# A change to a kernel

A Trainium2 kernel in raw Bass. Each change is traced through the code before it is run; then its result is given, and at the end why.

## The inputs

From the reference program:

~~~python
D_MODEL = 1024
BATCH = 1
SEQ = 256
DEPTH = 2
CHUNK = 64
D_FF = 4096
LN_EPS = 1e-5
NORM_EPS = 1e-6
H_A = 4
DK_A = 128
DV_A = 128
CONV_K = 4
A_QK = H_A * DK_A
A_V = H_A * DV_A
H_B = 4
D_B = 128
B_PREV = 8
REL_CLIP = 128
B_W = H_B * D_B
H_C = 8
HKV_C = 2
G_C = H_C // HKV_C
D_C = 64
WINDOW = 128
C_PREV = WINDOW // CHUNK
C_Q = H_C * D_C
C_KV = HKV_C * D_C
N_BRANCH = 3
IN_SPLITS = (A_QK, A_QK, A_V, H_A, H_A, A_V, B_W, B_W, B_W, C_Q, C_KV, C_KV)
D_IN = sum(IN_SPLITS)
N_EVEN = (DEPTH + 1) // 2
N_ODD = DEPTH // 2
EPS = 1e-6
ROPE_THETA = 10000.0
D_FF_2 = -(-(8 * D_MODEL) // (3 * 256)) * 256
CONV_WIDTH = D_MODEL // 2
POOL_WIDTH = D_MODEL - CONV_WIDTH
POOL_WINDOWS = (2, 4, 8, 16)
POOL_GROUP = POOL_WIDTH // len(POOL_WINDOWS)
SHORT_CONV_K = 3
EVEN_IN = 3 * CONV_WIDTH + POOL_WIDTH
HEAD_DIM = 64
NSA_WIDTH = D_MODEL // 2
NSA_HEADS = NSA_WIDTH // HEAD_DIM
NSA_KV_GROUPS = 2
GROUP_SIZE = NSA_HEADS // NSA_KV_GROUPS
KV_WIDTH = NSA_KV_GROUPS * HEAD_DIM
def setup_inputs(seed=0):
    out = dict(first_inputs(seed))
    for name, value in second_inputs(seed + 1).items():
        if name != "x":
            out[name + "_2"] = value
    return out
def setup_inputs(seed=0):
    import zlib
    import numpy as np
    out = dict(_drawn_inputs(seed))
    spreads = {}
    factors = {'b_in': 8.0,
     'a_log': 3.249,
     'gdn_norm_g': 8.0,
     'rel_bias': 8.0,
     'sinks': 8.0,
     'b_gate': 8.0,
     'q_norm_2': 8.0,
     'k_norm_2': 8.0,
     'cmp_pos_2': 6.027,
     'conf_dw_b_2': 7.311,
     'conf_ln_g_2': 4.925,
     'conf_ln_b_2': 8.0}
    for name, (base, spread) in spreads.items():
        noise = np.random.default_rng([zlib.crc32(name.encode()), seed]).standard_normal(out[name].shape)
        drawn = base * np.exp(spread * noise) if base else spread * noise
        out[name] = jnp.asarray(drawn.astype(out[name].dtype))
    for name, factor in factors.items():
        out[name] = (out[name] * factor).astype(out[name].dtype)
    return out
~~~

## The kernel

This version passes the check below. Parts that the changes do not touch are left out, as marked.

~~~python
from contextlib import ExitStack
import numpy as np
import concourse.bass as bass
from concourse import mybir
ALU = mybir.AluOpType
ACT = mybir.ActivationFunctionType
AX = mybir.AxisListType.X
F = mybir.dt.float32
R = mybir.dt.float32r
P = 128
T = 256
SKIP = False
# ... lines 13 to 59 left out
    for at, table in ((C_CM1, seen.astype(np.float32)), (C_CMB, np.where(seen, 0.0, NEG)),
                      (C_COS, np.cos(ang)), (C_SIN, np.sin(ang))):
# ... lines 62 to 86 left out
    def put(self, eng, fn, args, kw, tokens, sig=True):
# ... lines 88 to 107 left out
def build(nc, a, out, stop=None):
    with ExitStack() as ctx:
# ... lines 110 to 115 left out
        CO = sb("CO", [P, NCONST])
# ... lines 117 to 125 left out
        ST = sb("ST", [P, 64])
        PS = ctx.enter_context(nc.psum_tensor("PS", [P, 8, 512], F))
# ... lines 128 to 133 left out
        def at(off, name, shape, dt=F):
            n = 4
            for s in shape[1:]:
                n *= s
            assert off + n <= room, (name, off + n, room)
            if name not in made:
                tile = nc.alloc_sbuf_tensor_at(name, shape, dt, offset=base + off)
                made[name] = tile[tuple(slice(None) for _ in shape)]
            return made[name]
# ... lines 143 to 147 left out
        def trace(units):
            q = Queues(sems, {"sp": nc.sync.dma_start, "pool": nc.gpsimd.dma_start, "act": nc.scalar.dma_start})
            V, S, G, E = nc.vector, nc.scalar, nc.gpsimd, nc.tensor
            def pe(fn, *args, w=None, sig=False, **kw):
                return q.put("pe", fn, args, kw, w, sig=sig)
            def act(fn, *args, w=None, **kw):
                return q.put("act", fn, args, kw, w)
            def dve(fn, *args, w=None, **kw):
                return q.put("dve", fn, args, kw, w)
            def pool(fn, *args, w=None, **kw):
                return q.put("pool", fn, args, kw, w)
            cm = {n: CO[:, k * P:(k + 1) * P] for k, n in enumerate(CMAT)}
            ident = cm["ident"]
# ... lines 161 to 202 left out
            def bank():
                return free_banks.pop(0)
            def drop(b, *tok):
                free_banks.append((b, list(tok)))
# ... lines 207 to 238 left out
            def run(gen):
                for _ in gen:
                    pass
# ... lines 242 to 263 left out
            vec = {}
            vn = 0
            vec_tok = []
# ... lines 267 to 377 left out
            def out_rows(w, nk, xh, xl, xt, scale, ln, order=None):
                sts = {0: [], 1: []}
                for half in range(2):
                    bks = [bank(), bank()]
                    yield from rows(w, nk, half * 512, [(0, 512, bks)], xh, xl, xt, order)
                    for t in range(2):
                        tok = residual(half, t, bks[t][0], scale, done[t])
                        sts[t].append(stats(half, t, tok) if ln else tok)
                        if half == 1 and ln:
                            ln_finish(t, sts[t])
                            turn(t)
                if ln:
                    gbt[0] = s["xh"][1]
                else:
                    for t in range(2):
                        s["x"][t] = sts[t][1]
                        s["xh"][t] = sts[t]
                        turn(t)
# ... lines 396 to 466 left out
            def softmax_rows(sv, nh, pv, k, scale, w, sink=None):
# ... lines 468 to 479 left out
                for h in range(nh):
                    t4 = act(S.activation, pv[:, h, :], sv[:, h, :], ACT.Exp, bias=n_[:, h:h + 1], scale=scale,
# ... lines 482 to 488 left out
            def block_attention(l, q_ap, k_ap, v_ap, qk_tok, v_tok, group, k, toh, tol, res, kind, extra):
# ... lines 490 to 521 left out
                for n, h in enumerate(hs):
                    for kt in range(t + 1):
                        i = len(idx)
                        idx[h, kt] = i
                        tok = pe(E.transpose, tv[:, i, :], pv[:, n, kt * P:kt * P + P], ident,
# ... lines 527 to 530 left out
                yield
# ... lines 532 to 549 left out
                yield
            def split_out(b, r, m, nt, t0, t, toh, tol, tok):
# ... lines 552 to 554 left out
                t2 = dve(V.tensor_tensor, lo, src, hi.bitcast(F), ALU.subtract, w=[t1, tok])
                drop(b, t1, t2)
                return [t1, t2]
            def pipeline(gens, fill, each):
                live = []
                gens = list(gens)
                while gens or live:
                    new = [gens.pop(0)] if gens else []
                    keep = []
                    for n, g in enumerate(new + live):
                        if n == len(new + live) - 1:
                            fill(each)
                        try:
                            next(g)
                            keep.append(g)
                        except StopIteration:
                            pass
                    live = [g for g in keep if g not in new] + new
            def dump(OH, w):
                hh = OH[stop[1]]
                for t in range(2):
                    s["x"][t] = pool(G.tensor_tensor, X[:, t, 0:512].rearrange("p (h n) -> p h n", h=4),
# ... lines 577 to 582 left out
            def mixer1(l):
                K = 1024
# ... lines 585 to 605 left out
                r2 = pool(G.tensor_copy, RBX[:, 0:64], bcast(RBX[:, 64:65], 4, 64), w=r1)
                r3 = pool(G.tensor_copy, RBX[:, 256:384], bcast(RBX[:, 255:256], 4, 128), w=r1)
# ... lines 608 to 612 left out
                pz = pool(G.memset, QP[:, :, 0:3], 0.0)
                w_in = a["w_in"][l]
                qk = []
                for part, c0 in enumerate((2056, 2568)):
                    bks = [bank() for _ in range(4)]
                    run(cols(w_in, c0, 4, bks, xtok))
                    key = ("qb", "kb")[part]
                    for j in range(4):
                        qk.append(dve(V.tensor_scalar, QK[:, 4 * part + j, :], PS[:, bks[j][0], 0:T],
                                      vec[key, l][:, j:j + 1], 128.0 ** -0.5 if part == 0 else 1.0,
                                      ALU.add, ALU.mult, w=[done["c", j], vec_tok]))
                        drop(bks[j][0], qk[-1])
                bks = [bank(), bank()]
                run(rows(w_in, 8, 3080, [(0, 512, bks)], XTH, XTL, xtok))
# ... lines 627 to 631 left out
                bks = [bank() for _ in range(4)]
                run(cols(w_in, 3592, 4, bks, xtok))
                qc = []
                for j in range(4):
                    qc.append(dve(V.tensor_scalar, QC[:, j, :], PS[:, bks[j][0], 0:T], vec["qc", l][:, j:j + 1],
                                  None, ALU.add, w=[done["c", j], vec_tok]))
# ... lines 638 to 651 left out
                k1_ = dve(V.tensor_scalar, KC[:, 0, :], PS[:, kb_[0], 0:T], vec["kc", l], None, ALU.add,
                          w=[tk, vec_tok])
# ... lines 654 to 660 left out
                pe(E.matmul, PS[0:64, b_, 0:T], ident[:, 64:128], KC[:, 0, :], start=True, stop=True, w=[k1_, bw, co])
                tk = pe(E.matmul, PS[64:128, b_, 0:T], ident[:, 0:64], KC[:, 0, :], start=True, stop=True, sig=True)
# ... lines 663 to 668 left out
                W_ = {n: at(2048 * k, f"g{n}", [P, 4, P]) for k, n in enumerate(TL)}
# ... lines 670 to 675 left out
                def decays():
                    zt = [ready["z", 0], ready["z", 1]]
                    tb = act(S.activation, s2["BE"], BA[:, :, 0:4], ACT.Exp, scale=-1.0, w=zt)
# ... lines 679 to 681 left out
                    t1 = dve(V.tensor_tensor, s2["T1"], BA[:, :, 4:8], heads(smv["dt_bias", l], 2), ALU.add, w=[zt, sm_tok])
# ... lines 683 to 695 left out
                    t4 = dve(V.tensor_scalar, sc["T1"], sc["T1"], 0.0, None, ALU.max, w=t3)
                    t4 = dve(V.scalar_tensor_tensor, out=sc["T1"], in0=sc["T2"], scalar=2.0, in1=sc["T1"],
                             op0=ALU.mult, op1=ALU.add, w=t4)
                    tg_ = dve(V.scalar_tensor_tensor, out=s2["GG"], in0=s2["T1"], scalar=-1.0, in1=heads(EA, 2),
                              op0=ALU.mult, op1=ALU.mult, w=[t4, te])
                    ready["g"], ready["beta"] = tg_, tb
                def z_gate():
                    for t in range(2):
                        z1 = act(S.activation, Z[:, t, :], Z[:, t, :], ACT.Silu, w=ready["z", t])
                        ready["z", t] = pool(G.tensor_tensor, Z[:, t, :].rearrange("p (h n) -> p h n", h=4),
# ... lines 706 to 708 left out
                def conv_silu(j):
                    cw = [vec["conv", l, k][:, j:j + 1] for k in range(4)]
                    tc = dve(V.tensor_scalar, QX[:, j, :], QP[:, j, 3:259], cw[3], None, ALU.mult,
                             w=[ready["q", j], pz, vec_tok])
# ... lines 713 to 721 left out
                def square(pr):
                    src = QX[:, 2 * pr:2 * pr + 2, :].rearrange("p a b -> p (a b)")
                    nb["sq", pr] = act(S.activation, (SS, VN)[pr % 2], src, ACT.Square,
                                       w=[qx[pr // 2], nb.get(("mm", pr - 2))])
# ... lines 726 to 735 left out
                def roots():
                    b, _ = nb["b"]
                    t1 = act(S.activation, NR, PS[:, b, 0:16], ACT.Sqrt, bias=epsc[1e-6], w=[nb["mm", 3], epst])
                    drop(b, t1)
                    nb["rn"] = dve(V.reciprocal, NR, NR, w=t1)
                def turned():
                    b, bw = bank()
                    t1 = pe(E.transpose, PS[0:16, b, 0:P], NR, ident, w=[nb["rn"], bw], sig=True)
                    nb["rt"] = act(S.activation, NT, PS[0:16, b, 0:P], ACT.Copy, w=t1)
                    drop(b, nb["rt"])
                def norm(pr):
                    src = QX[:, 2 * pr:2 * pr + 2, :].rearrange("p a b -> p (a b)")
                    b, bw = bank()
                    for jj in range(2):
                        for t in range(2):
                            c_ = 8 * t + 2 * pr + jj
                            o_ = (2 * jj + t) * P
                            t1 = pe(E.matmul, PS[:, b, o_:o_ + P], ident[0:16, c_:c_ + 1].to_broadcast([16, P]), NT,
# ... lines 754 to 762 left out
                todo = []
                z_in = []
                def inputs_a():
                    for part in (0, None, 1, 2):
                        if part is None:
                            bks, ob = [bank(), bank()], [bank(), bank()]
                            gen = rows(w_in, 8, 1536, [(0, 8, ob), (8, 512, bks)], XTH, XTL, xtok)
                            for n, _ in enumerate(gen):
                                if n % 2:
                                    yield
# ... lines 773 to 781 left out
                            todo.append(decays)
                            todo.append(z_gate)
                            continue
                        bks = [bank() for _ in range(4)]
                        yield from cols(w_in, 512 * part, 4, bks, xtok)
                        for j in range(4 * part, 4 * part + 4):
                            ready["q", j] = act(S.activation, QP[:, j, 3:259], PS[:, bks[j % 4][0], 0:T], ACT.Identity,
                                                bias=vec["qkv", l][:, j:j + 1], w=[done["c", j % 4], vec_tok])
                            drop(bks[j % 4][0], ready["q", j])
                            if part == 2:
                                todo.insert(2 * (j - 8), lambda j=j: conv_silu(j))
                            else:
                                todo.append(lambda j=j: conv_silu(j))
                        if part == 1:
                            todo.extend(norms())
                gen = inputs_a()
                state = {"gen": gen, "spent": False}
                def fill(n):
                    for _ in range(n):
                        if not state["spent"]:
                            try:
                                next(state["gen"])
                            except StopIteration:
                                state["spent"] = True
                        if todo:
                            todo.pop(0)()
# ... lines 808 to 823 left out
                pipeline(gens, fill, 1)
                while not state["spent"]:
                    fill(1)
# ... lines 827 to 837 left out
                def branch(i, th, tl, xt):
                    n, slot = bg[i]
                    wb = a[f"w_br_{i}"][l]
                    for half in range(2):
                        hs = slice(half * 512, half * 512 + 512)
                        g = [bank(), bank()]
                        yield from rows(a["w_gate"][l], 8, n * D + half * 512, [(0, 512, g)], XTH, XTL, xtok)
# ... lines 845 to 851 left out
                        yield from rows(wb, 4, half * 512, [(0, 512, y)], th, tl, xt)
                        for t in range(2):
# ... lines 854 to 857 left out
                            if i != "b":
                                t1 = pool(G.tensor_tensor, m, m, GT[t], ALU.add, w=t1)
# ... lines 860 to 865 left out
                def others():
                    yield from branch("b", *OH["b"], lambda kt, t: res["b"])
                    yield from branch("c", *OH["c"], lambda kt, t: res["c"])
                state["gen"], state["spent"] = others(), False
                while todo:
                    fill(1)
# ... lines 872 to 874 left out
                for t in range(2):
                    ts = slice(t * P, t * P + P)
                    h4 = slice(4 * t, 4 * t + 4)
                    tx = pool(G.tensor_copy, W_["GX"], over(sc["GG"][:, h4], P), w=[tg_, oa, qn])
# ... lines 879 to 883 left out
                    t4 = act(S.activation, sc["EG"][:, h4], PS[:, b, 0:4], ACT.Exp, w=[t2, t3])
                    t5 = act(S.activation, sc["ER"][:, h4], PS[:, b, 4:8], ACT.Exp, w=t2)
                    drop(b, t3, t4, t5)
                    t6 = dve(V.tensor_tensor, sc["RE"][:, h4], sc["BE"][:, h4], sc["EG"][:, h4], ALU.mult, w=[t4, tb])
# ... lines 888 to 896 left out
                    for h in range(4):
                        td = act(S.activation, W_["DD"][:, h, :], W_["DD"][:, h, :], ACT.Exp,
                                 bias=sc["GC"][:, 4 * t + h:4 * t + h + 1], w=[t8, t3])
# ... lines 900 to 903 left out
                    for h in range(4):
                        t1 = pe(E.transpose, kv[:, h, :], QX[:, 4 + h, ts], ident, w=[qn, bw1], sig=True)
                    for h in range(4):
                        t2 = pe(E.transpose, vv[:, h, :], QX[:, 8 + h, ts], ident, w=[qx, bw2], sig=True)
                    fill(1)
# ... lines 909 to 913 left out
                    t6_ = pool(G.tensor_tensor, W_["QDT"], QX[:, 0:4, ts], W_["EGR"], ALU.mult, w=[qn, t7])
# ... lines 915 to 924 left out
                    fill(1)
                    t3 = dve(V.tensor_tensor, W_["LL"], kk, W_["DD"], ALU.mult, w=[t1, td])
                    drop(b1, t3)
                    for h in range(4):
                        t4 = dve(V.scalar_tensor_tensor, out=W_["LL"][:, h, :], in0=W_["LL"][:, h, :],
# ... lines 930 to 937 left out
                    for h in range(4):
                        t1 = pe(E.transpose, lt[:, h, :], W_["LL"][:, h, :], ident, w=[t4, bw1], sig=True)
                    for h in range(4):
                        t2 = pe(E.transpose, av[:, h, :], W_["QKD"][:, h, :], ident, w=[t5, bw2], sig=True)
                    fill(1)
# ... lines 943 to 946 left out
                    t1 = dve(V.tensor_tensor, W_["BB"], W_["LL"], heads(cm["m1"], 4), ALU.mult, w=t4)
                    tB = dve(V.scalar_tensor_tensor, out=W_["BB"], in0=W_["BB"], scalar=-1.0, in1=heads(ident, 4),
                             op0=ALU.mult, op1=ALU.add, w=t1)
                    t2 = dve(V.tensor_tensor, W_["BT"], W_["LT"], heads(cm["t1"], 4), ALU.mult, w=tl_)
                    tT = dve(V.scalar_tensor_tensor, out=W_["BT"], in0=W_["BT"], scalar=-1.0, in1=heads(ident, 4),
                             op0=ALU.mult, op1=ALU.add, w=t2)
                    msr = [None, None]
                    for n, sz in enumerate((2, 4, 8, 16, 32)):
                        ms = W_[f"MS{n % 2}"]
                        t1 = pool(G.tensor_tensor, ms, W_["LT"], heads(cm[f"t{sz}"], 4), ALU.mult, w=[tl_, msr[n % 2]])
# ... lines 957 to 962 left out
                        fill(1)
                        t3 = act(S.activation, W_["PW"], pv, ACT.Copy, w=t2)
                        drop(b, t3)
                        if sz < 32:
                            b1, bw1 = bank()
                            p1 = PS[:, b1, :].rearrange("p (h n) -> p h n", h=4)
                            for h in range(4):
                                t4 = pe(E.matmul, p1[:, h, :], W_["BT"][:, h, :], W_["PW"][:, h, :], start=True,
# ... lines 971 to 976 left out
                        if sz < 32:
                            tB = dve(V.scalar_tensor_tensor, out=W_["BB"], in0=p1, scalar=-1.0, in1=W_["BB"],
                                     op0=ALU.mult, op1=ALU.add, w=t4)
# ... lines 980 to 983 left out
                        fill(1)
# ... lines 985 to 994 left out
                    fill(1)
# ... lines 996 to 1000 left out
                    for c in range(2):
# ... lines 1002 to 1004 left out
                        else:
# ... lines 1006 to 1009 left out
                            fill(1)
# ... lines 1011 to 1026 left out
                        if not (t == 1 and c == 1):
                            fill(1)
# ... lines 1029 to 1041 left out
                    t1 = act(S.activation, sc["Z1"][:, 0:4], sc["Z1"][:, 0:4], ACT.Sqrt, bias=epsc[1e-6],
# ... lines 1043 to 1047 left out
                    fill(1)
# ... lines 1049 to 1052 left out
                while not state["spent"]:
                    fill(1)
# ... lines 1055 to 1058 left out
                run(branch("a", *OH["a"], lambda kt, t: ready["o", kt, t]))
# ... lines 1060 to 1065 left out
                run(out_rows(a["w_out"][l], 8, XTH, XTL, lambda kt, t: mt[kt, t], 1.0, True))
            def rms_turn(t):
                HN = at(80 * 1024, "HN", [P, 2, D])
                o = 40 + 2 * t
                t1 = act(S.activation, HN[:, t, :], X[:, t, :], ACT.Square, accum_out=ST[:, o:o + 1], w=s["x"][t])
                t2 = power(ST[:, o + 1:o + 2], ST[:, o:o + 1], 1.0 / D, 1e-6, t1, epst)
                t3 = []
                for half in range(2):
                    hs = slice(half * 512, half * 512 + 512)
                    t3.append(dve(V.scalar_tensor_tensor, out=HN[:, t, hs], in0=X[:, t, hs],
                                  scalar=ST[:, o + 1:o + 2], in1=s["rg"][:, hs], op0=ALU.mult, op1=ALU.mult,
                                  w=[t1, t2, s["rgt"]]))
                for k, v in to_hl(lambda k: HN[:, t, k * P:k * P + P], 8, t, XTH, XTL, 0, *t3).items():
                    s["xt"][k, t] = v
                s["rgr"] = t3
            def split_sb(src, hi, lo, w):
                t1 = act(S.activation, hi, src, ACT.Copy, w=w)
                return [t1, dve(V.tensor_tensor, lo, src, hi.bitcast(F), ALU.subtract, w=[w, t1])]
            def mixer_even():
                K = 1024
# ... lines 1086 to 1092 left out
                PL = at(38 * K, "PL", [P, 4, T])
                YC = at(42 * K, "YC", [P, 4, T])
                PW_ = at(46 * K, "PW_", [P, 4, P])
                w = a["w_in_even_2"][0]
                pw = q.dma("pool", "ld1", PW_, a["pool_w_2"][0].rearrange("g c d -> c g d"))
                pads = [pool(G.memset, CV[:, :, 0:2], 0.0), pool(G.memset, VP[:, :, 0:16], 0.0),
                        pool(G.memset, S0[:, 0:16], 0.0), pool(G.memset, S1[:, 0:16], 0.0)]
                tk, yt, todo = {}, {}, []
                def pooled(g):
# ... lines 1102 to 1110 left out
                    t2 = dve(V.scalar_tensor_tensor, out=PL[:, g, 16:T], in0=cur[:, 32:16 + T], scalar=1.0 / win,
                             in1=VP[:, g, 32:16 + T], op0=ALU.mult, op1=ALU.subtract, w=t1)
                    t3 = dve(V.tensor_tensor, PL[:, g, 0:16], cur[:, 16:32], CO[:, c0:c0 + 16], ALU.mult, w=[t1, co])
                    tk["pl", g] = [t2, dve(V.tensor_tensor, PL[:, g, 0:16], PL[:, g, 0:16], VP[:, g, 16:32],
                                           ALU.subtract, w=t3)]
                def mixed(g):
                    b, bw = bank()
                    t4 = pe(E.matmul, PS[:, b, 0:T], PW_[:, g, :], PL[:, g, :], start=True, stop=True,
                            w=[pw, tk["pl", g], bw], sig=True)
                    sc_ = vec["pool_scale"][:, g:g + 1]
                    t5 = act(S.activation, YTH[:, 4 + g, :], PS[:, b, 0:T], ACT.Copy, scale=sc_, w=t4)
                    t6 = dve(V.scalar_tensor_tensor, out=YTL[:, 4 + g, :], in0=PS[:, b, 0:T], scalar=sc_,
                             in1=YTH[:, 4 + g, :].bitcast(F), op0=ALU.mult, op1=ALU.subtract, w=[t4, t5])
                    drop(b, t5, t6)
                    yt[4 + g] = [t5, t6]
                def convolved(j):
                    cw = [vec["conva", k][:, j:j + 1] for k in range(3)]
                    t1 = dve(V.tensor_scalar, YC[:, j, :], CV[:, j, 2:2 + T], cw[2], None, ALU.mult,
                             w=[tk[2, j], pads, vec_tok])
# ... lines 1130 to 1133 left out
                for part in (3, 1, 2, 0):
                    bks = [bank() for _ in range(4)]
                    for _ in cols(w, 512 * part, 4, bks, xtok):
                        for _ in range(2):
                            if todo:
                                todo.pop(0)()
                    for j in range(4):
# ... lines 1141 to 1153 left out
                        if part == 2:
                            todo.append(lambda j=j: convolved(j))
                        elif part == 3:
                            todo.append(lambda j=j: pooled(j))
                            if j:
                                todo.append(lambda j=j: mixed(j - 1))
                            if j == 3:
                                todo.append(lambda j=j: mixed(j))
                run(out_rows(a["w_out_even_2"][0], 8, YTH, YTL, lambda kt, t: yt[kt], 1.0, False, [4, 6, 0, 2]))
            def mixer_odd():
                K = 1024
                W1 = [at(16 * K * n, f"W1{n}", [P, 16, 256]) for n in range(2)]
                OTH, OTL = at(32 * K, "OTH", [P, 8, T], R), at(40 * K, "OTL", [P, 8, T], R)
                RT = [at(48 * K + 3584 * n, f"RT{n}", [P, 14, 64]) for n in range(2)]
                FB = [at((32 + 4 * n) * K, f"FB{n}", [P, 16, 2, 32]) for n in range(2)]
                RO = [at(56 * K + 3584 * n, f"RO{n}", [P, 14, 64]) for n in range(2)]
                TM = [at(int(63.5 * K) + 1792 * n, f"TM{n}", [P, 14, 32]) for n in range(2)]
                GH = at(40 * K, "GH", [P, 2, 2, 2, 4, 32])
                G1 = at(int(83.5 * K), "G1", [64, 2, 256])
                VV = at(int(67.5 * K), "VV", [P, 3, 2, P])
# ... lines 1174 to 1191 stand in the diff
                MS = SX[:, 304:336]
                w = a["w_in_odd_2"][0]
# ... lines 1194 to 1200 stand in the diff
                      pool(G.tensor_copy, NW[:, 10:12, :], heads(smv["k_norm"][:, 64:128], 2), w=sm_tok)]
                zc, zt, todo = [], {}, []
                def conv(k, j):
                    cw = vec["dw", k][:, j:j + 1]
                    if k == 0:
                        zt[j] = dve(V.tensor_scalar, ZA[:, j, :], ZC[:, j, 0:T], cw,
                                    vec["conf_b"][:, j:j + 1], ALU.mult, ALU.add, w=[zc, zp, vec_tok])
# ... lines 1208 to 1218 stand in the diff
                    return bks
                rt = {0: [], 1: []}
                vt = {0: [], 1: []}
                ro = {0: [], 1: []}
                bks = project(512, 512)
                for t in range(2):
                    pv = PS[:, bks[t][0], :].rearrange("p (x g d) -> p x g d", x=4, d=64)
                    t1 = act(S.activation, RT[t][:, 12:14, :], pv[:, 0], ACT.Copy, w=done[t])
                    t2 = act(S.activation, VV[:, 2, t, :], PS[:, bks[t][0], 128:256], ACT.Copy, w=done[t])
                    t3 = act(S.activation, RT[t][:, 8:10, :], pv[:, 2], ACT.Copy, w=done[t])
                    t4 = act(S.activation, VV[:, 0, t, :], PS[:, bks[t][0], 384:512], ACT.Copy, w=done[t])
                    drop(bks[t][0], t4)
                    rt[t] += [t1, t3]
                    vt[t] += [t2, t4]
# ... lines 1233 to 1244 left out
                def rotate(t, h0, h1, normed, *w):
# ... lines 1246 to 1250 left out
                    t1 = act(S.activation, ms, ms, ACT.Sqrt, bias=epsc[1e-6], scale=1.0 / 64, w=[t1, epst])
# ... lines 1252 to 1258 left out
                    t2 = pool(G.tensor_tensor, ta, x2, si_, ALU.mult, w=[t1, co, ro[0]])
                    t3 = dve(V.tensor_tensor, y1, x1, co_, ALU.mult, w=t1)
                    t5 = pool(G.tensor_tensor, tb, x1, si_, ALU.mult, w=[t1, ro[0]])
                    t4 = dve(V.tensor_tensor, y1, y1, ta, ALU.subtract, w=[t2, t3])
                    t6 = dve(V.tensor_tensor, y2, x2, co_, ALU.mult, w=t1)
                    t7 = dve(V.tensor_tensor, y2, y2, tb, ALU.add, w=[t5, t6])
                    ro[t] += [t4, t7]
                    return [t4, t7]
# ... lines 1267 to 1276 left out
                fm = [pool(G.memset, FB[n], 0.0, w=s["x"][1]) for n in range(2)]
                for t in range(2):
                    kd.append(pool(G.tensor_copy, KD2[:, t], RO[t][:, 8:12, :].unsqueeze(2).to_broadcast([P, 4, 2, 64]),
                                   w=ro[t]))
                for part, c0 in ((1, 1816), (0, 1304)):
                    bks = [bank() for _ in range(4)]
                    run(cols(w, c0, 4, bks, xtok))
                    for j in range(4):
                        src = PS[:, bks[j][0], 0:T]
                        if part == 1:
                            t1 = act(S.activation, SG_[:, j, :], src, ACT.Sigmoid, w=done["c", j])
                            sg = t1
                        else:
                            t1 = dve(V.tensor_tensor, ZC[:, j, 30:30 + T], src, SG_[:, j, :], ALU.mult,
# ... lines 1291 to 1300 stand in the diff
                                  ACT.Copy, w=done[t]))
                    drop(bks[t][0], rq[t])
                fb = []
                for n in range(2):
                    b, bw = bank()
                    for g in range(2):
                        t1 = pe(E.transpose, PS[:, b, g * P:g * P + P], PRS[:, n, g].rearrange("p b d -> p (b d)"),
                                ident, w=[rd[n], bw], sig=True)
                    base_ = PS[:, b, 0:256]
                    src = bass.AP(base_.tensor, base_.offset, [list(base_.ap[0]), [1, 16], [P, 2], [8, 15]])
                    po = vec["cmp_pos"][:, 16 * n:16 * n + 16].unsqueeze(2).unsqueeze(3).to_broadcast([P, 16, 2, 15])
                    t2 = dve(V.tensor_tensor, FB[n][:, :, :, 0:15], src, po, ALU.add, w=[t1, fm[n], vec_tok])
                    drop(b, t2)
                    fb.append(t2)
                g1 = []
                for n in range(2):
                    b, bw = bank()
                    for j in range(16):
                        t1 = pe(E.matmul, PS[0:64, b, 0:256], FB[n][:, j].rearrange("p g n -> p (g n)"),
# ... lines 1320 to 1325 stand in the diff
                def features(t, src, dst, wt):
                    b, bw = bank()
                    for k in range(4):
                        t1 = pe(E.transpose, PS[:, b, k * P:k * P + P], src(k), ident, w=[wt, bw], sig=True)
                    t2 = act(S.activation, dst[:, :, t * P:t * P + P], PS[:, b, :].rearrange("p (k n) -> p k n", k=4),
                             ACT.Copy, w=[t1, thid])
                    drop(b, t2)
                    qkt.append(t2)
                b, bw = bank()
                for n in range(2):
                    for m in range(2):
                        c0 = 64 * (2 * n + m)
                        t1 = pe(E.transpose, PS[:, b, c0:c0 + 64], G1[:, n, m * P:m * P + P], ident[0:64, 0:64],
                                w=[g1[n], bw], sig=True)
                gh = [act(S.activation, GH[:, n, m],
                          PS[:, b, 64 * (2 * n + m):64 * (2 * n + m) + 64].rearrange("p (g i) -> p g i", g=2)
                          .unsqueeze(2).to_broadcast([P, 2, 4, 32]), ACT.Copy, w=t1)
# ... lines 1343 to 1355 left out
                for i in range(4):
                    r = slice(32 * i, 32 * i + 32)
                    t2 = act(S.activation, VCB[r, i], PS[r, b, 128:256].rearrange("p (g d) -> p g d", g=2), ACT.Copy,
                             w=[t1, vz])
                    vcc.append(t2)
                kr = PS[:, b, 0:128].rearrange("p (g d) -> p g d", g=2)
                t3 = act(S.activation, KCN[:, :, 0, :], kr, ACT.Square, w=[t1, thid])
                ms = MS[:, 24:26]
                t3 = dve(V.tensor_reduce, ms, KCN[:, :, 0, :], AX, ALU.add, w=t3)
                t3 = act(S.activation, ms, ms, ACT.Sqrt, bias=epsc[1e-6], scale=1.0 / 64, w=[t3, epst])
                t3 = dve(V.reciprocal, ms, ms, w=t3)
                t4 = dve(V.tensor_tensor, KCN[:, :, 0, :], kr, over(ms, 64), ALU.mult, w=[t3, t1])
                drop(b, t2, t4)
                t4 = dve(V.tensor_tensor, KCN[:, :, 0, :], KCN[:, :, 0, :], heads(smv["k_norm"][:, 128:192], 2),
                         ALU.mult, w=[t4, sm_tok])
                t4 = dve(V.tensor_copy, KCN[:, :, 1, :], KCN[:, :, 0, :], w=t4)
                b, bw = bank()
                for g in range(2):
                    t1 = pe(E.transpose, PS[:, b, g * P:g * P + P], KCN[:, g].rearrange("p c d -> p (c d)"), ident,
                            w=[t4, bw], sig=True)
# ... lines 1376 to 1382 left out
                def compressed(n, t, par):
                    PCM = PCMS[n % 2]
# ... lines 1385 to 1390 left out
                    t2 = dve(V.tensor_tensor, PCM, sv, heads(CO[:, C_CMB + 32 * t:C_CMB + 32 * t + 32], 4), ALU.add,
                             w=[t1, pcr.get(n - 2), ro[0], ro[1], co])
# ... lines 1393 to 1396 left out
                    for i in range(4):
                        t4 = act(S.activation, PCM[:, i, :], PCM[:, i, :], ACT.Exp, bias=m_[:, i:i + 1], scale=0.125, w=t3)
                    yield
                    t4 = dve(V.tensor_tensor, PCM, PCM, heads(CO[:, C_CM1 + 32 * t:C_CM1 + 32 * t + 32], 4), ALU.mult, w=t4)
                    t5 = dve(V.tensor_reduce, su, PCM, AX, ALU.add, w=t4)
# ... lines 1402 to 1406 left out
                    t6 = pe(E.transpose, PS[:, b, 0:P], PCM.rearrange("p h n -> p (h n)"), ident, w=[t5, bw], sig=True)
                    t7 = act(S.activation, PTC[:, n, :], PS[:, b, 0:P], ACT.Copy, w=t6)
# ... lines 1409 to 1411 left out
                    yield
                ot = {0: [], 1: []}
                def item(t, hs, k):
# ... lines 1415 to 1420 left out
                    for x in range(2):
# ... lines 1422 to 1424 left out
                        for n, h in enumerate(hs):
# ... lines 1426 to 1429 left out
                            t1 = pe(E.matmul, o_[:, t * P:t * P + P], ident, cm["causal"], start=False, stop=True,
# ... lines 1431 to 1447 left out
                    yield
                    pt = PB[k % 2]
                    tp = []
                    for x in range(2):
# ... lines 1452 to 1454 left out
                        for n in range(2):
                            for kt in range(t + 1):
                                t1 = pe(E.transpose, PS[:, b, i * P:i * P + P], pv[:, x, n, kt * P:kt * P + P], ident,
# ... lines 1458 to 1463 left out
                    yield
                    nc_, tc = ptc[t, par]
                    b, bw = bank()
                    for n, h in enumerate(hs):
# ... lines 1468 to 1470 left out
                            for kt in range(t + 1):
                                c0 = (x * 2 * (t + 1) + n * (t + 1) + kt) * P
                                pe(E.matmul, o_, VV[:, x, kt, 64 * g:64 * g + 64], pt[:, c0:c0 + P],
                                   start=x == 0 and kt == 0, stop=False, w=[tp, vt[0], vt[1], bw])
                        i = h // 2
                        t1 = pe(E.matmul, o_, VCB[:, i, g, :], PTC[:, nc_, :],
                                start=False, stop=True, w=[tc, vcc], sig=True)
                    ot[t].append(split_out(b, 64 * par, 64, 2, hs[0] // 2, t, OTH, OTL, t1))
                    yield
# ... lines 1480 to 1489 stand in the diff
                                w=[zt[j], bw], sig=True)
                    o = 44 + 8 * t
# ... lines 1492 to 1503 stand in the diff
                                 bias=vec["conf_lb"][:, j:j + 1], scale=vec["conf_lg"][:, j:j + 1], w=[t1, vec_tok])
# ... lines 1505 to 1511 stand in the diff
                    raise Stage()
            def store():
                toks = [q.dma("sp", "st", out[0, t * P:(t + 1) * P, :], X[:, t, :], s["x"][t]) for t in range(2)]
                q.wait("sp", toks[-1])
            try:
                for l in range(2 if not SKIP else 0):
                    load_gb(a["ln1_g"][l:l + 1, :], a["ln1_b"][l:l + 1, :])
                    if l == 0:
                        s["next"] = "x"
                        x_turn(0)
                        x_turn(1)
                    s["next"] = "x"
                    ffn(a["w_ff1_in"][l], a["w_ff1_in"][l], a["w_ff1_out"][l], 0, 4096, 4096, xtok, 0.5, True, f"a{l}")
                    finish_here(f"a{l}")
                    s["next"] = "x"
# ... lines 1527 to 1532 left out
                    s["next"] = "x" if l == 0 else "rms"
# ... lines 1534 to 1543 left out
                for i in range(2):
                    s["next"] = "rms"
# ... lines 1546 to 1549 left out
                    s["next"] = "rms" if i == 0 else ""
# ... lines 1551 to 1563 left out
        def _(e):
            q.play("sp", e)
        @block.gpsimd
        def _(e):
            q.play("pool", e)
        @block.scalar
        def _(e):
            q.play("act", e)
        @block.vector
        def _(e):
            q.play("dve", e)
        @block.tensor
        def _(e):
            q.play("pe", e)
_INS = ['x', 'ln1_g', 'ln1_b', 'w_ff1_in', 'w_ff1_out', 'w_in', 'b_in', 'conv_w', 'a_log', 'dt_bias',
# ... lines 1579 to 1582 left out
        'conf_dw_2', 'conf_dw_b_2', 'conf_ln_g_2', 'conf_ln_b_2', 'w_out_odd_2']
# ... lines 1584 to 1598 left out
~~~

## The check

Each version is built for the chip and then run in the instruction-level simulator with its race detector on. The run must end, and the outputs must be finite and agree with the reference within bounds. A version can fail by a data race, a semaphore race, a deadlock, NaN or inf, wrong values, a read of memory that it has not written, or a refusal by the build. The simulator fills memory that was never written with NaN and refuses most reads of bytes that still belong to an earlier tile. The race detector takes semaphore waits and drains, with what follows from them, as order. Queue order serves between TensorE's matmuls and transposes, except in the row-tile case below; on another engine it does not order a compute instruction's write after an earlier compute instruction's read, whatever the distance. It also counts as data races, when nothing orders them, two engines on one PSUM bank and 32-partition quadrant, reads included; two matmuls from different row tiles of one tiling mode into one bank and quadrant; and two Pool instructions in which different Q7 cores both read or both write the same 16 partitions, the cores being counted from each operand's start partition. A wait on an engine's compute instruction covers its earlier compute instructions. Most reads of SBUF or PSUM bytes last written under another tensor's name are refused, padding included.

## Change 1, to the kernel above

~~~diff
--- before.py
+++ after.py
@@ -1174,18 +1174,18 @@
                 ZC = at(int(70.5 * K), "ZC", [P, 4, 30 + T])
                 ZA = at(int(75.5 * K), "ZA", [P, 4, T])
                 SG_ = at(int(79.5 * K), "SGc", [P, 4, T])
-                ZN = at(int(83.5 * K), "ZN", [P, 512])
+                ZN = [at(int((83.5 + 6 * n) * K), f"ZN{n}", [P, 512]) for n in range(2)]
                 ZS = at(int(85.5 * K), "ZS", [P, 4, T])
                 PRS = at(int(89.5 * K), "PRS", [P, 2, 2, 2, 64])
                 W2 = at(int(91.5 * K), "W2", [P, 2, 2, 64])
-                VCB = at(int(85.5 * K), "VCB", [P, 4, 2, 64])
+                VCB = at(int(79.5 * K), "VCB", [P, 4, 2, 64])
                 QTT, KTT = at(0, "QTT", [P, 4, T]), at(4 * K, "KTT", [P, 4, T])
                 PA = [at((8 + 4 * n) * K, f"PA{n}", [P, 1024]) for n in range(2)]
                 PB = [at((16 + 4 * n) * K, f"PB{n}", [P, 1024]) for n in range(2)]
                 KD2 = at(44 * K, "KD2", [P, 2, 4, 2, 64])
                 KCN = at(28 * K, "KCN", [P, 2, 2, 64])
                 KCT = at(29 * K, "KCT", [P, 2, 32])
-                PTC = at(int(29.5 * K), "PTC", [P, 4, P])
+                PTC = at(int(81.5 * K), "PTC", [P, 4, P])
                 PCMS = [at(48 * K + 512 * n, f"PCM{n}", [P, 4, 32]) for n in range(2)]
                 NW = GB[:, 1, 0:768].rearrange("p (h d) -> p h d", d=64)
                 GA = SX[:, 256:304].rearrange("p (t h k) -> p t h k", t=2, k=3)
@@ -1194,7 +1194,6 @@
                 w1 = [q.dma("pool", f"ld{1 + n}", W1[n], a["cmp_w1_2"][0, n].rearrange("(j p) n -> p j n", p=P), s["xt"][7, 1], s["x"][1])
                       for n in range(2)]
                 w2 = q.dma("pool", "ld3", W2, a["cmp_w2_2"][0].rearrange("k (m p) d -> p k m d", p=P), s["x"][1])
-                vz = pool(G.memset, VCB, 0.0, w=[s["xt"][7, 0], s["xt"][7, 1]])
                 zp = pool(G.memset, ZC[:, :, 0:30], 0.0, w=s["x"][1])
                 nw = [pool(G.tensor_copy, NW[:, 0:8, :], heads(smv["q_norm"], 8), w=[sm_tok]),
                       pool(G.tensor_copy, NW[:, 8:10, :], heads(smv["k_norm"][:, 0:64], 2), w=sm_tok),
@@ -1208,11 +1207,31 @@
                     else:
                         zt[j] = dve(V.scalar_tensor_tensor, out=ZA[:, j, :], in0=ZC[:, j, k:k + T], scalar=cw,
                                     in1=ZA[:, j, :], op0=ALU.mult, op1=ALU.add, w=zt[j])
-                def fill(n):
-                    n = int(4 * n)
+                def taps(n):
                     for k, j in todo[:n]:
                         conv(k, j)
                     del todo[:n]
+                DG = [at(24 * K + 512 * n, f"DG{n}", [P, P]) for n in range(8)]
+                used = {}
+                def conv_pe():
+                    b, bw = bank()
+                    for j in range(2):
+                        for k in range(31):
+                            n = 31 * j + k
+                            dg = pool(G.tensor_tensor, DG[n % 8], ident, vec["dw", k][:, j:j + 1].to_broadcast([P, P]),
+                                      ALU.mult, w=[thid, used.get(n - 8), vec_tok])
+                            used[n] = pe(E.matmul, PS[:, b, j * T:j * T + T], DG[n % 8], ZC[:, j, k:k + T],
+                                         start=k == 0, stop=k == 30, w=[dg, zc, zp, bw], sig=True)
+                            yield
+                    for j in range(2):
+                        zt[j] = act(S.activation, ZA[:, j, :], PS[:, b, j * T:j * T + T], ACT.Identity,
+                                    bias=vec["conf_b"][:, j:j + 1], w=[used[n], zc, vec_tok])
+                    drop(b, zt[1])
+                cpe = conv_pe()
+                def fill(n):
+                    taps(3)
+                    for _ in range(n):
+                        next(cpe, None)
                 def project(c0, wd):
                     bks = [bank(), bank()]
                     run(rows(w, 8, c0, [(0, wd, bks)], XTH, XTL, xtok))
@@ -1291,10 +1310,11 @@
                                      w=[done["c", j], sg, zp])
                             zc.append(t1)
                         drop(bks[j][0], t1)
-                todo += [(k, j) for k in range(31) for j in range(4)]
+                vz = pool(G.memset, VCB, 0.0, w=zc)
+                todo += [(k, j) for k in range(31) for j in (2, 3)]
                 bks = [bank(), bank()]
                 for _ in rows(w, 8, 0, [(0, 512, bks)], XTH, XTL, xtok):
-                    fill(0.25)
+                    taps(2)
                 rq = []
                 for t in range(2):
                     rq.append(act(S.activation, RT[t][:, 0:8, :], PS[:, bks[t][0], :].rearrange("p (h d) -> p h d", d=64),
@@ -1320,6 +1340,7 @@
                                 W1[n][:, j, :], start=j == 0, stop=j == 15, w=[fb[n], w1[n], bw], sig=j == 15)
                     g1.append(act(S.activation, G1[:, n, :], PS[0:64, b, 0:256], ACT.Gelu_apprx_tanh, w=t1))
                     drop(b, g1[n])
+                    taps(9)
                     rotate(n, 0, 8, 8, rq[n])
                 thid = t1
                 qkt = []
@@ -1480,10 +1501,11 @@
                 items = [(t, hs) for t in range(2) for hs in ([0, 2], [4, 6], [1, 3], [5, 7])]
                 small_ = [compressed(n, t, par) for n, (t, par) in enumerate(((0, 0), (0, 1), (1, 0), (1, 1)))]
                 big_ = [item(t, hs, k) for k, (t, hs) in enumerate(items)]
-                pipeline([small_[0], big_[0], small_[1], big_[1], small_[2], big_[2], small_[3]] + big_[3:], fill, 2)
-                fill(31)
                 cf = {}
-                for t in range(2):
+                def conformer(t):
+                    if t == 0:
+                        taps(31)
+                        run(cpe)
                     b, bw = bank()
                     for j in range(4):
                         t1 = pe(E.transpose, PS[:, b, j * P:j * P + P], ZA[:, j, t * P:t * P + P], ident,
@@ -1492,12 +1514,13 @@
                     t2 = dve(V.bn_stats, ST[:, o:o + 6], PS[:, b, :], w=t1)
                     t2 = dve(V.bn_aggr, ST[:, o + 6:o + 8], ST[:, o:o + 6], w=t2)
                     t3 = power(ST[:, o:o + 1], ST[:, o + 7:o + 8], 1.0, 1e-6, t2, epst)
-                    t4 = dve(V.tensor_scalar, ZN, PS[:, b, :], ST[:, o + 6:o + 7], ST[:, o:o + 1],
-                             ALU.subtract, ALU.mult, w=[t2, t3, cf.get(0)])
+                    t4 = dve(V.tensor_scalar, ZN[t], PS[:, b, :], ST[:, o + 6:o + 7], ST[:, o:o + 1],
+                             ALU.subtract, ALU.mult, w=[t2, t3])
                     drop(b, t4)
+                    yield
                     b, bw = bank()
                     for j in range(4):
-                        t1 = pe(E.transpose, PS[:, b, j * P:j * P + P], ZN[:, j * P:j * P + P], ident,
+                        t1 = pe(E.transpose, PS[:, b, j * P:j * P + P], ZN[t][:, j * P:j * P + P], ident,
                                 w=[t4, bw], sig=True)
                     for j in range(4):
                         t5 = act(S.activation, ZS[:, j, t * P:t * P + P], PS[:, b, j * P:j * P + P], ACT.Silu,
@@ -1505,7 +1528,11 @@
                     drop(b, t5)
                     ts = slice(t * P, t * P + P)
                     cf[t] = split_sb(ZS[:, :, ts], OTH[:, 4:8, ts], OTL[:, 4:8, ts], t5)
-                run(out_rows(a["w_out_odd_2"][0], 8, OTH, OTL, lambda kt, t: ot[t] if kt < 4 else cf[t], 1.0, False))
+                    yield
+                pipeline([small_[0], big_[0], small_[1], big_[1], small_[2], big_[2], small_[3]] + big_[3:6]
+                         + [conformer(0), conformer(1)] + big_[6:], fill, 7)
+                run(out_rows(a["w_out_odd_2"][0], 8, OTH, OTL, lambda kt, t: ot[t] if kt < 4 else cf[t], 1.0, False,
+                             [4, 6, 0, 2]))
             YH = PP = PT = SC = None
             def finish_here(name):
                 if stop == name:
~~~

### Trace

**1. The diff, hunk by hunk.**
- Layout: `ZN` becomes `ZN0` (83.5K) and `ZN1` (89.5K). `VCB` moves from 85.5K to 79.5K, and `PTC` from 29.5K to 81.5K.
- The `vz` memset leaves the top.
- `fill` is split into `taps` and `conv_pe`. New are `DG0`..`DG7` at 24K, dict `used`, and one held PSUM bank.
- `vz` returns with `w=zc`. `todo` keeps only j = 2, 3. The rows loop calls `taps(2)`.
- `taps(9)` enters the `g1` loop.
- The conformer becomes a generator inside the pipeline, and the wait `cf.get(0)` goes.
- The pipeline gets each = 7, and `out_rows` gets order `[4, 6, 0, 2]`.

**2. Map in bytes per partition.**
- `W1` holds 0-16K and 16-32K. `DG` holds 8*512 = 4096, so 24-28K. `KCN` starts at 28K and `PB` ends at 24K.
- `SG_` is 79.5-83.5K. `VCB` (4*2*64*4 = 2K) takes 79.5-81.5K and `PTC` (2K) takes 81.5-83.5K, both on dead `SG_`.
- `ZN0` at 83.5-85.5K lies on `G1`. `ZN1` at 89.5-91.5K lies on `PRS`.
- `W2` already reaches 92.5K, so room is not exceeded.

**3. Does `VCB` clear `SG_` too early?** `SG_` is read by the four DVE products that form `zc`. The memset comes after the part loop with all four tokens in `zc`, and each product waited on `sg`. The writes `VCB[r, i]` wait on `[t1, vz]`. The old waits on `s["xt"]` guarded the `HN` bytes. `zc` follows matmuls that read the transposed inputs, and `SG_` already stood on 80-83.5K. The region is ordered.

**4. Does `PTC` meet the `SG_` readers?** Its writer is ACT `t7`, with `w=t6`. `t6` waits on `t5`, which in the printed lines is a DVE reduce issued after `zc`, and a wait on it covers earlier DVE work. Lines 1402 to 1406 are left out and may extend `t5`. Each `PTC[:, n, :]` is written whole before the item matmul waits on `tc`, so no `SG_` bytes are read under the new name.

**5. `DG` ring.** At n = 0, `used.get(-8)` is None and the Pool write waits on `thid`. That token is the n = 1, j = 15 matmul, the last reader of `W1[1]`; those matmuls had waited on the `w1` DMA. At n = 8, `DG0` is rewritten after `used[0]`. At n = 35 (j = 1, k = 4), slot 3 waits on `used[27]`. At n = 61, slot 5 waits on `used[53]`. Every matmul waits on its `dg`, so the RAW, WAR and WAW orders are explicit.

**6. Is `thid` bound when `conv_pe` first runs?** The printed rows and `g1` loops call `taps`, not `fill`. The first printed `fill` is in the pipeline, after `thid = t1`. `rotate` does not change the outer `t1`.

**7. Operands.** Pool reads `ident` and a broadcast `[P, 1]`, both SBUF and both from partition 0, and writes SBUF. `DG.T @ ZC[:, j, k:k+T]` gives w_k times the shifted row. The largest index is 30 + 256 = 286, the width of `ZC`. Zeros off the diagonal multiply finite values, since `zp` and `zc` fill `ZC` completely. These are float32 products, so the loss is small.

**8. Do two groups in one bank damage each other?** j = 0 writes columns 0-255, finishing at n = 30. The j = 1 start at n = 31 clears has-written bits for the bank, not data (the Trainium skill, "PSUM — Partial Sum Buffer"). j = 0 never accumulates again, so its sum stays. Both ACT copies wait on `used[n]` with n = 61, so ACT cannot touch the bank during a matmul. `drop(b, zt[1])` names the later ACT token, and the wait rule makes that cover the first copy.

**9. The `ZA` writer is now ACT for j = 0, 1.** It waits on `zc`, which reaches `zp` and `s["x"][1]`, as the DVE writer did. DVE writes rows 2 and 3 only. The transposes wait on `zt[j]`.

**10. Are all taps issued before the conformer?** There are 31*2 = 62 entries, with k = 0 first for each j. The `g1` loop takes 18. The list has `small_[0]` to `big_[5]` in positions 1 to 10, so `conformer(0)` starts in round 11, after ten calls `fill(7)`: 30 taps and 70 steps of `cpe`. The generator has 62 yields, so step 63 (ninth call) finishes it. 18 + 30 leaves 14 at most, and `taps(31)` takes those. All four `zt` are final.

**11. Removed wait `cf.get(0)`.** It protected the single `ZN` between t = 0 and t = 1. In round 12 `conformer(1)` stage one is issued before `conformer(0)` stage two, but they use `ZN0` and `ZN1`. Could `ZN0` overwrite `G1` still being read? `bn_stats` waits on a PE transpose issued after the `G1` transposes, and `t4` waits on `t2`. The `PRS` transposes are also earlier PE work. Both overlays are covered.

**12. Early writes into `OTH`/`OTL` rows 4 to 7.** These are 36-40K (`FB1`) and 44-48K (`KD2`). `FB1` is read by the `g1` matmuls. `KD2` should be read by the feature transposes before the pipeline; that call is left out. `split_sb` waits on `t5`, which waits on later PE transposes and so covers them. Items write heads into rows 0 to 3 (`hs[0] // 2`, two rows), so they are disjoint.

**13. `ST` and scratch.** The conformer uses columns 44-51 and 52-59. The item scratch lines are left out, so an overlap cannot be shown; the visible small buffers (`MS`, `GA`) are in `SX`.

**14. Bank supply.** `conv_pe` holds one of eight banks until round 9. `conformer` drops before each yield. Two items with two score banks each, plus `conv_pe`, plus a transient pair gives about seven. The exact hold of an item across its yield is left out. Waits name tokens recorded earlier in the trace, so no cycle forms.

**15. Output order.** `[4, 6, 0, 2]` with nk = 8 is what `mixer_even` passes, and it starts with the `cf` rows. The lambda is indexed by kt, so rows 0 to 3 still get `ot[t]`. The residual follows all these matmuls, so later `HN` writes at 80-88K come after reads of `VCB`, `PTC`, `ZN0` and `ZS`.

**16. Weighing.** No visible fault was found. The riskiest new access is `DG` over `W1[1]` with its eight-slot reuse, closed by `w=[thid, used.get(n - 8), vec_tok]`. What remains is left-out item scratch, bank holding, and any hidden `fill` call. The forecast is a pass.

Verdict before the run: it passes the check (chance of passing: 84 in 100).

### Result

The version passed the check.

## Why change 1 passed

A near version failed with a data race:

~~~text
RaceCondition: Single-core race (core 0)
WRITE(ZN_136) without proper synchronization with prior op READ(ZN_136) which is PE instruction #10466, but this WRITE is only synchronized with PE instructions through #10455.
Prior Instruction I-23540 :  PE Matmult wait:S[s_dve]>=1790 out=[dt.float32@PS_set+3072:[[4096, 128], [1, 128]]] in=[dt.float32@CO_set:[[2624, 128], [1, 128]], dt.float32@ZN_136_set:[[512, 128], [1, 128]]] start_tensor_calc=True stop_tensor_calc=True is_transpose=True tile_size=(128, 128) tile_position=(0, 0)  update:S[s_pe]++1
[cut]
~~~

From that version to this one:

~~~diff
--- before.py
+++ after.py
@@ -1175,5 +1175,5 @@
                 ZA = at(int(75.5 * K), "ZA", [P, 4, T])
                 SG_ = at(int(79.5 * K), "SGc", [P, 4, T])
-                ZN = at(int(83.5 * K), "ZN", [P, 512])
+                ZN = [at(int((83.5 + 6 * n) * K), f"ZN{n}", [P, 512]) for n in range(2)]
                 ZS = at(int(85.5 * K), "ZS", [P, 4, T])
                 PRS = at(int(89.5 * K), "PRS", [P, 2, 2, 2, 64])
@@ -1515,13 +1515,12 @@
                     t2 = dve(V.bn_aggr, ST[:, o + 6:o + 8], ST[:, o:o + 6], w=t2)
                     t3 = power(ST[:, o:o + 1], ST[:, o + 7:o + 8], 1.0, 1e-6, t2, epst)
-                    t4 = dve(V.tensor_scalar, ZN, PS[:, b, :], ST[:, o + 6:o + 7], ST[:, o:o + 1],
-                             ALU.subtract, ALU.mult, w=[t2, t3, cf.get("zn")])
+                    t4 = dve(V.tensor_scalar, ZN[t], PS[:, b, :], ST[:, o + 6:o + 7], ST[:, o:o + 1],
+                             ALU.subtract, ALU.mult, w=[t2, t3])
                     drop(b, t4)
                     yield
                     b, bw = bank()
                     for j in range(4):
-                        t1 = pe(E.transpose, PS[:, b, j * P:j * P + P], ZN[:, j * P:j * P + P], ident,
+                        t1 = pe(E.transpose, PS[:, b, j * P:j * P + P], ZN[t][:, j * P:j * P + P], ident,
                                 w=[t4, bw], sig=True)
-                    cf["zn"] = t1
                     for j in range(4):
                         t5 = act(S.activation, ZS[:, j, t * P:t * P + P], PS[:, b, j * P:j * P + P], ACT.Silu,
~~~

The easiest break is the scratch between the conformer's two halves. `pipeline` walks `new + live`, so in round 12 `conformer(1)` stage one is issued before `conformer(0)` stage two. Its DVE write for t = 1 therefore stands before the PE transposes that read the t = 0 result. With one `ZN`, `cf.get("zn")` is evaluated before `cf["zn"] = t1` has run and returns None, so it adds no wait to `w=[t2, t3, ...]`.

The write still waits on its own `ZA` transposes through `t2`. Those are likely the PE work "through #10455". PE then runs on to #10466, a transpose reading `ZN_136` into `PS_set+3072`. 3072 is 6*512, bank 6 column 0, so this is the j = 0 transpose, likely of `conformer(0)` stage two. Nothing holds the write behind it. The deciding rule is in the message: the write must be synchronized with that read.

The list `ZN` with `f"ZN{n}"`, written and read as `ZN[t]`, gives each half its own 2K (83.5-85.5K and 89.5-91.5K), so no wait between halves is needed. In the kernel before the change, `for t in range(2)` issued t = 0 whole, and `cf.get(0)` held a real token. If the t = 1 write landed first in the near version, t = 0 would read the wrong rows; not run.

On a chip. No chip run of this version is shown, and a pass in the simulator leaves that open.

The trace in hindsight. The forecast was right. Step 11 decides it: it finds the round-12 order and closes it with `ZN0` and `ZN1`, exactly what the near version lacked. Recounted: the `DG` slots (35 gives slot 3 and `used[27]`, 61 gives slot 5 and `used[53]`), 62 yields ending in the ninth `fill(7)`, and 18 + 30 taps leaving at most 14. Step 16 ranks `DG` as the riskiest access, though the near run broke at `ZN`. Steps 4, 12, 13 and 14 rested partly on left-out lines: what may extend `t5`, the `KD2` readers, the item scratch, and how long items hold banks. The pass settles those and the hidden `fill` doubt for the simulator only.

To carry over. When a loop body becomes a generator in a pipeline that steps new entries first, check whether each token fetched with `get` is already set in the interleaved issue order. If it is not, check that the two instances use separate scratch.
